# A change to a kernel

A Trainium2 kernel in Tile. Each change is traced through the code before it is run; then its result is given, and at the end why.

## The inputs

From the reference program:

~~~python
D_MODEL = 1024
BATCH = 1
SEQ = 256
DEPTH = 1
DEC_BATCH = 1
DEC_SEQ = 1024
PAST_LEN = 512
GRID_W = 64
D_MIX = D_MODEL
CHUNK = 128
N_DIR = 2
EPS = 1e-6
SSD_INNER = D_MIX // 2
SSD_HEAD_DIM = 64
SSD_HEADS = SSD_INNER // SSD_HEAD_DIM
SSD_GROUPS = 2
SSD_STATE = 128
SSD_CONV = 5
SSD_CONV_DIM = SSD_INNER + 2 * SSD_GROUPS * SSD_STATE
SGU_DIM = D_MIX // 4
SGU_HEADS = 4
SGU_HEAD_DIM = SGU_DIM // SGU_HEADS
S5_DIM = D_MIX // 4
S5_GROUP_CH = 16
S5_GROUPS = S5_DIM // S5_GROUP_CH
S5_STATE = 64
D_FF = 4 * D_MODEL
OFF_Z = 0
OFF_XBC = OFF_Z + SSD_INNER
OFF_DT = OFF_XBC + SSD_CONV_DIM
OFF_SGU = OFF_DT + N_DIR * SSD_HEADS
OFF_S5 = OFF_SGU + 2 * SGU_DIM
IN_DIM = OFF_S5 + S5_DIM
kernel_name = 'hybrid_ssd_sgu_s5_diffusion_step'
_first_inputs = setup_inputs
_narrow_inputs = setup_inputs
~~~

The reference program's inputs, by name, type and shape:

~~~text
x_prompt: float32 [1, 256, 1024]
x_sample: float32 [1, 1024, 1024]
state_ssd: float32 [1, 1, 2, 8, 64, 128]
state_s5_re: float32 [1, 1, 2, 16, 64]
state_s5_im: float32 [1, 1, 2, 16, 64]
c: float32 [1, 1024]
c_ctx: float32 [1024]
ada_w: float32 [1, 1024, 6144]
ada_b: float32 [1, 6144]
norm1_g: float32 [1, 1024]
norm2_g: float32 [1, 1024]
w_in: float32 [1, 1024, 2320]
ssd_conv_w: float32 [1, 5, 1024]
ssd_conv_b: float32 [1, 1024]
ssd_dt_bias: float32 [1, 2, 8]
ssd_a_log: float32 [1, 2, 8]
ssd_d: float32 [1, 8]
ssd_norm_g: float32 [1, 512]
sgu_norm_g: float32 [1, 256]
sgu_w: float32 [1, 4, 128, 128]
sgu_b: float32 [1, 4, 128]
s5_lambda_re: float32 [1, 2, 16, 64]
s5_lambda_im: float32 [1, 2, 16, 64]
s5_log_dt: float32 [1, 2, 16]
s5_b_re: float32 [1, 16, 64, 16]
s5_b_im: float32 [1, 16, 64, 16]
s5_c_re: float32 [1, 16, 16, 64]
s5_c_im: float32 [1, 16, 16, 64]
s5_d: float32 [1, 256]
s5_glu_w: float32 [1, 256, 256]
s5_glu_b: float32 [1, 256]
w_out: float32 [1, 1024, 1024]
ffn_w1: float32 [1, 1024, 4096]
ffn_w2: float32 [1, 4096, 1024]
final_norm_g: float32 [1024]
~~~

## The kernel

This version passes the check below. Parts that the changes do not touch are left out, as marked.

~~~python
import math
from contextlib import ExitStack, contextmanager
import numpy as np
import concourse.bass as bass
import concourse.tile as tile
from concourse import mybir
from concourse._compat import with_exitstack
F32 = mybir.dt.float32
F32R = mybir.dt.float32r
ACT = mybir.ActivationFunctionType
ALU = mybir.AluOpType
PSUM = bass.MemoryType.PSUM
DRAM = bass.MemoryType.DRAM
D = 1024
KD = 8
NCTX = 256
NLAT = 1024
NT = NCTX + NLAT
# ... lines 19 to 22 left out
XW = 1284
JP = 163
# ... lines 25 to 33 left out
def trunk_kernel(ctx: ExitStack, tc: tile.TileContext, I, O):
    nc = tc.nc
    V, S, G, T = nc.vector, nc.scalar, nc.gpsimd, nc.tensor
    def load(dst, src, eng=None):
        (eng or nc.sync).dma_start(out=dst, in_=src)
    def f32(ap):
        return ap.bitcast(F32)
    def tt(out, a, b, op, eng=V):
        eng.tensor_tensor(out=out, in0=a, in1=b, op=op)
    def stt(out, a, sc, b, op0, op1):
        V.scalar_tensor_tensor(out=out, in0=a, scalar=sc, in1=b, op0=op0, op1=op1)
    def act(out, in_, func, **kw):
        S.activation(out=out, in_=in_, func=func, **kw)
# ... lines 47 to 56 left out
    cst = ctx.enter_context(tc.tile_pool(name="cst", bufs=1))
    dram = ctx.enter_context(tc.tile_pool(name="dram", bufs=1, space=DRAM))
    big = ctx.enter_context(tc.tile_pool(name="big", bufs=1))
    wp = ctx.enter_context(tc.tile_pool(name="wp", bufs=2))
# ... lines 61 to 63 left out
    y_d = dram.tile([512, NT], F32, name="y_d")
# ... lines 65 to 73 left out
    pk1 = cst.tile([128, PK1_N], F32, name="pk1")
    load(pk1, I["pk1"])
    pk2 = cst.tile([128, PK2_N], F32, name="pk2")
    def field(name, pk3=None):
        t, tab = (pk1, PK1) if name in PK1 else (pk2, PK2) if name in PK2 else (pk3, PK3)
        o, shape = tab[name]
        n = int(np.prod(shape))
        v = t[:, o:o + n]
        if len(shape) == 2:
            v = v.rearrange("p (a b) -> p a b", a=shape[0])
        return v
    cT, adab, g1 = field("cT"), field("adab"), field("g1")
    g2, gf, ident, tri = field("g2"), field("gf"), field("ident"), field("tri")
    convw, convb, ssdg, sgug = field("convw"), field("convb"), field("ssdg"), field("sgug")
    glub, dtb, alog, dcol = field("glub"), field("dtb"), field("alog"), field("dcol")
    ones = cst.tile([128, 128], F32, name="ones")
    G.memset(ones, 1.0)
    epst = cst.tile([128, 1], F32, name="epst")
    G.memset(epst, EPS)
# ... lines 93 to 98 left out
    nega = cst.tile([128, 16], F32, name="nega")
    ps = ctx.enter_context(tc.tile_pool(name="ps", bufs=1, space=PSUM))
    psw = [None]
    @contextmanager
    def banks(name):
        with tc.tile_pool(name=name, bufs=1, space=PSUM) as psw[0]:
            yield
    psA = ExitStack()
    psA.enter_context(banks("psA"))
    def bank(tag, bufs=1):
        return (psw[0] if tag[0] == "w" else ps).tile([128, 512], F32, tag=tag, name=f"ps_{tag}", bufs=bufs)
    sc = cst.tile([128, 8, 32], F32, name="sc")
    V.memset(sc, 0.0)
    th = cst.tile([128, 8, 2], F32, name="thc")
    act(th, cT, ACT.Tanh, scale=0.5)
    stt(th, th, 1.0, cT, ALU.add, ALU.mult)
    V.tensor_scalar(out=sc[:, :, 0:2], in0=th, scalar1=0.5, scalar2=None, op0=ALU.mult)
    hi = [None] * 3
    lo = [None] * 3
    def big_tiles(t):
        n = TILES[t][1]
        hi[t] = big.tile([128, KD, n], F32R, tag=f"hi{t}", name=f"hi{t}")
        lo[t] = big.tile([128, KD, n], F32R, tag=f"lo{t}", name=f"lo{t}")
    def adaln(q, wtile, W=1024):
        n = W // 4
        J = n // 128
        pa = bank("ad")[:, 0:n]
        for k in range(8):
            w = wtile()
            load(w, I["ada_w"][k * 128:(k + 1) * 128, q * W:(q + 1) * W])
            for i in range(4):
                T.matmul(pa[32 * i:32 * i + 32, :], lhsT=sc[:, k, :],
                         rhs=w[:, i * n:(i + 1) * n], start=(k == 0), stop=(k == 7))
            if k < 7:
                yield
        rw = cst.tile([128, 256], F32, tag="adar", name="adar", bufs=1)[:, 0:n]
        S.copy(rw, pa)
        pt = bank("ad")[:, 0:n]
        for j in range(J):
            T.transpose(pt[:, j * 128:(j + 1) * 128], rw[:, j * 128:(j + 1) * 128], ident)
        cs = slice(q * 4 * J, (q + 1) * 4 * J)
        tt(mod[:, cs, :].rearrange("p (i j) s -> p i j s", i=4),
           pt.rearrange("p (j i z) -> p i j z", j=J, i=4)[:, :, :, 0:2],
           adab[:, cs].rearrange("p (i j) -> p i j", i=4).unsqueeze(3).to_broadcast([128, 4, J, 2]),
           ALU.add)
        yield
# ... lines 145 to 152 stand in the diff
        for j in range(nb):
            for i, q in enumerate(sq):
                T.matmul(p[:, j:j + 1], lhsT=q[:, j * 128:(j + 1) * 128], rhs=ones[:, 0:1],
                         start=(i == 0), stop=(i == len(sq) - 1))
        rstd(p[:, 0:nb], rt, d)
        p = bank(tag, bufs)
# ... lines 159 to 165 stand in the diff
        wh = wp.tile([128, 8, 128], F32R, tag="wh", name="wh", bufs=2)
        wl = wp.tile([128, 8, 128], F32R, tag="wl", name="wl", bufs=2)
        split(wh, wl, raw)
        return wh, wl
    def mm3(out, wh, wl, xh, xl, nk):
        for k in range(nk):
            T.matmul(out, lhsT=wh(k), rhs=xh(k), start=(k == 0), stop=False)
            T.matmul(out, lhsT=wh(k), rhs=xl(k), start=False, stop=False)
            T.matmul(out, lhsT=wl(k), rhs=xh(k), start=False, stop=(k == nk - 1))
    def proj_tile(t, w):
        p = bank("mm", 2)
        n = TILES[t][1]
        mm3(p[:, :n], lambda k: w[0][:, k, :], lambda k: w[1][:, k, :],
            lambda k: hi[t][:, k, :], lambda k: lo[t][:, k, :], KD)
        return p[:, :n]
    evp = ctx.enter_context(tc.tile_pool(name="evp", bufs=1))
    pcv = ctx.enter_context(tc.tile_pool(name="pcv", bufs=1))
    p1 = ctx.enter_context(tc.tile_pool(name="p1", bufs=1))
    def xbt(name, shape, dt=F32):
        return p1.tile(shape, dt, tag="xb", name=name, bufs=2)
    def cvt(name, shape, dt=F32):
        return pcv.tile(shape, dt, tag="cv", name=name, bufs=2)
    def ev(name, dt=F32):
        return evp.tile([128, 512], dt, tag="ev", name=name, bufs=7)
    BLK = [(t, o) for t in range(3) for o in range(0, TILES[t][1], 256)]
# ... lines 191 to 200 stand in the diff
        t, o = BLK[i]
        sq = []
        for j in range(4):
# ... lines 204 to 213 stand in the diff
            x = xb_[i][:, k]
            stt(x, x, gs1[:, k, s:s + 1], r, ALU.mult, ALU.mult)
            act(h, x, ACT.Identity, bias=mod[:, k, s:s + 1])
# ... lines 217 to 223 stand in the diff
            for _ in adaln(q, lambda: stage.pop(0)):
                pass
        stt(gs1, mod[:, 8:16, :], 1.0, g1.unsqueeze(2).to_broadcast([128, 8, 2]), ALU.add, ALU.mult)
    s5h0, s5dd = field("h0"), field("s5dd")
    s5rho = cst.tile([128, 16], F32, name="s5rho")
    s5fin = cst.tile([128, 2, 2, 8], F32, name="s5fin")
    def s5_tables(pool, tmp):
        def tl(name, shape=(128, 16)):
            return tmp.tile(list(shape), F32, name=name)
        R = {}
        c = pool.tile([128, 2, 8, 16], F32, name="s5c")
        bb = pool.tile([128, 2, 2, 8, 16], F32, name="bb")
        pwy = pool.tile([128, 2, 8, 2, 9], F32, name="pwy")
        pwx = pool.tile([128, 2, 8, 2, 8], F32, name="pwx")
        el = pool.tile([128, 2, 16, 17], F32, name="el")
        eh = pool.tile([128, 2, 16, 9], F32, name="eh")
        pk3 = tmp.tile([128, PK3_N], F32, name="pk3")
        load(pk3, I["pk3"])
        lre, lim, st = field("lamre", pk3), field("lamim", pk3), tl("step")
# ... lines 243 to 248 stand in the diff
        mag = tl("mag")
        act(mag, xr_, ACT.Exp)
        k = tl("kk")
        V.tensor_scalar(out=k, in0=xi, scalar1=1.0 / TWO_PI, scalar2=MAGIC, op0=ALU.mult, op1=ALU.add)
        V.tensor_scalar(out=k, in0=k, scalar1=-MAGIC, scalar2=None, op0=ALU.add)
        for cc in (PI_HI, PI_MID, PI_LO):
            stt(xi, k, -cc, xi, ALU.mult, ALU.add)
        PI_F = float(np.nextafter(np.float32(math.pi), np.float32(0)))
        V.tensor_scalar(out=xi, in0=xi, scalar1=-PI_F, scalar2=PI_F, op0=ALU.max, op1=ALU.min)
        xc = tl("xc_")
        V.tensor_scalar(out=xc, in0=xi, scalar1=math.pi / 2, scalar2=None, op0=ALU.is_gt)
        V.tensor_scalar(out=xc, in0=xc, scalar1=-TWO_PI, scalar2=math.pi / 2, op0=ALU.mult, op1=ALU.add)
        tt(xc, xc, xi, ALU.add)
        V.tensor_scalar(out=xc, in0=xc, scalar1=-PI_F, scalar2=PI_F, op0=ALU.max, op1=ALU.min)
        ph = tmp.tile([128, 2, 16], F32, name="ph")
        act(ph[:, 0], xc, ACT.Sin)
        act(ph[:, 1], xi, ACT.Sin)
        lb = tmp.tile([128, 2, 16], F32, name="lb")
        for i in range(2):
            tt(lb[:, i], ph[:, i], mag, ALU.mult)
        t1, t2 = tl("t1_"), tl("t2_")
        tt(t1, lre, lre, ALU.mult)
        tt(t2, lim, lim, ALU.mult)
        tt(t1, t1, t2, ALU.add)
        inv = tl("inv")
        V.reciprocal(out=inv, in_=t1)
        nr = tl("nr")
        V.tensor_scalar(out=nr, in0=lb[:, 0], scalar1=-1.0, scalar2=None, op0=ALU.add)
        cf = tmp.tile([128, 2, 16], F32, name="cf")
        tt(t1, nr, lre, ALU.mult)
        tt(t2, lb[:, 1], lim, ALU.mult)
        tt(t1, t1, t2, ALU.add)
        tt(cf[:, 0], t1, inv, ALU.mult)
        tt(t1, lb[:, 1], lre, ALU.mult)
        tt(t2, nr, lim, ALU.mult)
        tt(t1, t1, t2, ALU.subtract)
        tt(cf[:, 1], t1, inv, ALU.mult)
        ta = tmp.tile([128, 2, 8, 16], F32, name="ta_")
        tb = tmp.tile([128, 2, 8, 16], F32, name="tb_")
        for d in range(2):
            cfr = [cf[:, i, d * 8:(d + 1) * 8].unsqueeze(2).to_broadcast([128, 8, 16]) for i in range(2)]
            cmul(bb[:, 0, d], bb[:, 1, d], cfr[0], cfr[1], b[:, 0], b[:, 1], ta[:, 0], tb[:, 0], V)
        V.tensor_copy(out=c[:, 0], in_=c0[:, 0])
        V.tensor_scalar(out=c[:, 1], in0=c0[:, 1], scalar1=-1.0, scalar2=None, op0=ALU.mult)
        pw = tmp.tile([128, 2, 16, 9], F32, name="pw")
# ... lines 294 to 310 left out
        act(s5rho, xr_, ACT.Exp, scale=8.0)
# ... lines 312 to 316 left out
        for i in range(3):
            dst = el[:, :, :, 1] if i == 2 else u[1 + i]
            cmul(dst[:, 0], dst[:, 1], src[:, 0], src[:, 1], src[:, 0], src[:, 1], g1_, g2_, G)
            src = dst
        for tab, top in ((el, 16), (eh, 8)):
            G.memset(tab[:, 0, :, 0:1], 1.0)
            G.memset(tab[:, 1, :, 0:1], 0.0)
            if tab is eh:
                for i in range(2):
                    G.tensor_copy(out=eh[:, i, :, 1:2], in_=el[:, i, :, 16:17])
            m = 1
            while m < top:
                bc = [tab[:, i, :, m:m + 1].to_broadcast([128, 16, m]) for i in range(2)]
                cmul(tab[:, 0, :, m + 1:2 * m + 1], tab[:, 1, :, m + 1:2 * m + 1],
                     tab[:, 0, :, 1:m + 1], tab[:, 1, :, 1:m + 1], bc[0], bc[1],
                     gp1[:, :, 0:m], gp2[:, :, 0:m], G)
# ... lines 333 to 335 left out
    def s5_prep(pool, R, gp, pk, bds):
        E = G
# ... lines 338 to 349 left out
        for par in range(2):
            for i in range(2):
                S.copy(yz[i * 64:(i + 1) * 64, par, :],
                       Y[par * 64:(par + 1) * 64, i].rearrange("p d k c -> p (d k c)"))
        load(yc_d[gp], yz.rearrange("p a n -> p (a n)"), nc.scalar)
        AB = wp.tile([128, 8, 128], F32, tag="wraw", name="AB", bufs=2).rearrange("p a b -> p (a b)")
# ... lines 356 to 365 left out
        px = bank("w", 5)
        for d in range(2):
            for i in range(2):
                T.transpose(px[:, (d * 2 + i) * 128:(d * 2 + i + 1) * 128],
                            X[:, i, d].rearrange("p k c -> p (k c)"), ident)
        xT_ = pool.tile([128, 512], F32, tag="xT_", name="xT_", bufs=1)
        S.copy(xT_, px)
        load(xt_d[gp], xT_, nc.scalar)
        bd = bds[gp % 2]
        for par in range(2):
            G.tensor_copy(out=bd[par * 64:(par + 1) * 64, :, :, par * 16:(par + 1) * 16],
# ... lines 377 to 391 left out
        cmul(o[0], o[1], L[0], L[1], H[0], H[1], ea, eb, G)
        for i in range(2):
            G.tensor_copy(out=Et[:, i, :, 161:162], in_=dg(eh, i)[:, :, 8:9])
        S.copy(Et[:, :, :, 0:33], Et[:, :, :, 33:66])
        S.copy(Et[:, :, :, 162:196], Et[:, :, :, 33:67])
        load(et_d[gp], Et.rearrange("p a b c -> p (a b c)"), nc.scalar)
    def s5_taps(pool, pk, hf):
        kt = pool.tile([128, 240], F32, tag="kt", name="kt", bufs=1)
        S.copy(kt[:, 112:240], pk[:, 0:128])
        S.copy(kt[:, 0:112], pk[:, 128:240])
        tt(kt[:, 112:128], kt[:, 112:128], pk[:, 240:256], ALU.add)
        for tau in range(8):
            load(kt_d[hf * 8:(hf + 1) * 8, tau].rearrange("g c n -> g c n"), kt[:, (7 - tau) * 16:(7 - tau) * 16 + 128], nc.scalar)
    def s5_prep_all(pool, R):
        bds = [pool.tile([128, 2, 2, 32], F32, name=f"bd{i}") for i in range(2)]
        for z in bds:
            G.memset(z, 0.0)
        for hf in range(2):
            pk = bank("w", 5)
            for a in range(4):
                s5_prep(pool, R, hf * 4 + a, pk, bds)
                if a < 3:
                    yield
            s5_taps(pool, pk, hf)
            yield
    def s5_in_start(m):
        us = cvt("us", [128, 8, JP])
        for pad in (0, 33, 162):
            G.memset(us[:, :, pad:pad + 1], 0.0)
        return us
    def s5_in_tile(t, w, us):
        p = proj_tile(t, w)
        if t == 0:
            S.copy(us[:, :, 1:33], p.rearrange("p (j t) -> p t j", t=8))
        else:
            S.copy(us[:, :, 34:162].rearrange("p t (w j) -> p t w j", j=2)[:, :, :, t - 1],
# ... lines 428 to 431 left out
    def s5_main(pool, gp, s5zm):
# ... lines 433 to 443 left out
        for d in range(2):
# ... lines 445 to 450 left out
            if d == 0:
                e_ = [Et[:, i, 0, 0:JP] for i in range(2)]
            else:
                e_ = [Et[:, i, 1, 33:196][:, ::-1] for i in range(2)]
            eb_ = [z.unsqueeze(1).to_broadcast([128, 2, JP]) for z in e_]
# ... lines 456 to 473 left out
            hb = pool.tile([128, 2, JP], F32, tag="hb", name="hb", bufs=2)
            tt(ha, Gt, eb_[0], ALU.mult, G)
            tt(hb, Gt, eb_[1], ALU.mult, G)
            at = 32 if d == 0 else 1
            for par in range(2):
                rs = slice(par * 64, (par + 1) * 64)
                tt(Ht[0:64, par, :], ha[rs, 0], hb[rs, 1], ALU.subtract, G)
                tt(Ht[64:128, par, :], ha[rs, 1], hb[rs, 0], ALU.add, G)
                for i in range(2):
                    S.copy(s5fin[rs, i, d, gp:gp + 1], Ht[i * 64:(i + 1) * 64, par, at:at + 1])
            Hs.append(Ht)
        yield
        py = bank("w", 5)
        y2 = pool.tile([128, 2, 161], F32, tag="y2", name="y2", bufs=2)
        for par in range(2):
            o = py[:, par * 161:(par + 1) * 161]
# ... lines 490 to 497 left out
    def s5_glu():
        gw = ev("gw").rearrange("p (k m) -> p k m", k=2)
# ... lines 500 to 507 left out
        for m in range(2):
# ... lines 509 to 511 left out
            for t0, tn in ((0, 3), (3, 3), (6, 2)):
                pg = bank("mm", 2)[:, 0:tn * 161]
# ... lines 514 to 516 left out
                sg = ev("sg")[:, 0:tn * 161]
# ... lines 518 to 525 left out
    sguw = ev("sguw").rearrange("p (h q) -> p h q", h=4)
    load(sguw, I["sguwT"], nc.scalar)
    sgub = ev("sgub")[:, 0:256].rearrange("p (a q) -> p a q", a=2)
# ... lines 529 to 536 left out
            raw = wp.tile([128, 8, 128], F32, tag="wraw", name="wraw", bufs=2)
# ... lines 538 to 545 left out
    def vdt(c, wv):
        t = 0 if c < 2 else (1 if c < 6 else 2)
        o = c * 128 - TILES[t][0]
        p = bank("mm", 2)
        mm3(p[:, :272], lambda k: hi[t][:, k, o:o + 128], lambda k: lo[t][:, k, o:o + 128],
            lambda k: wv[k // 4][0][:, k % 4, :], lambda k: wv[k // 4][1][:, k % 4, :], KD)
        if c % 5 == 0:
            va.append(xbt("va", [128, 5, 256]))
        S.copy(va[c // 5][:, c % 5, :], p[:, 0:256])
        V.tensor_copy(out=dtr[:, c, :], in_=p[:, 256:272])
    def sgu_mix():
        for v in va:
            act(v, v, ACT.Gelu_apprx_tanh)
        for c in range(NCH):
            vq = ev("vq")[:, 0:256]
            act(vq, va[c // 5][:, c % 5, :], ACT.Square, accum_out=vss[:, c:c + 1])
        rstd(vss, vr, 256)
        for c in range(NCH):
            v = va[c // 5][:, c % 5, :]
            V.tensor_scalar(out=v, in0=v, scalar1=vr[:, c:c + 1], scalar2=None, op0=ALU.mult)
            pm = bank("mm", 2)
# ... lines 567 to 569 left out
            mx = ev("vq")[:, 0:256].rearrange("p (a b) -> p a b", a=2)
            for a in range(2):
                stt(mx[:, a, :], pm[:, a * 128:(a + 1) * 128], sgug[:, a:a + 1], sgub[:, a, :], ALU.mult, ALU.add)
# ... lines 573 to 577 left out
    def dt_chain():
        def small(name, shape):
            t_ = ev(name)[:, 0:160]
            return t_.rearrange("p (a b) -> p a b", a=shape[1])
        x = small("dtx", [128, NCH, 16])
        tt(x, dtr, dtb.unsqueeze(1).to_broadcast([128, NCH, 16]), ALU.add)
        e = small("dte", [128, NCH, 16])
        act(e, x, ACT.Abs)
        act(e, e, ACT.Exp, scale=-1.0)
        u1 = small("dtu", [128, NCH, 16])
        V.tensor_scalar(out=u1, in0=e, scalar1=1.0, scalar2=None, op0=ALU.add)
        ln = small("dtl", [128, NCH, 16])
        act(ln, u1, ACT.Ln)
        V.tensor_scalar(out=u1, in0=u1, scalar1=-1.0, scalar2=None, op0=ALU.add)
        iz = small("dtz", [128, NCH, 16])
        V.tensor_scalar(out=iz, in0=u1, scalar1=0.0, scalar2=None, op0=ALU.is_equal)
        tt(ln, ln, iz, ALU.add)
        tt(u1, u1, iz, ALU.add)
        V.reciprocal(out=u1, in_=u1)
# ... lines 597 to 602 left out
        for d in range(2):
            tt(dta[:, d, :].rearrange("p (c h) -> p c h", h=8), DTD[:, d, :].rearrange("p (c h) -> p c h", h=8),
               nega[:, d * 8:(d + 1) * 8].unsqueeze(1).to_broadcast([128, NCH, 8]), ALU.mult)
        pc = bank("ad")
# ... lines 607 to 609 left out
        S.copy(col[:, 0], pc[:, 0:80])
        act(col[:, 1], pc[:, 80:160], ACT.Copy, scale=-1.0)
        act(wdec.rearrange("p d c -> p (d c)"), pc[:, 160:320], ACT.Exp)
        tt(wdec[:, 1], wdec[:, 1], DTD[:, 1], ALU.mult)
        act(dtot.rearrange("p d c -> p (d c)"), pc[:, 320:480], ACT.Exp)
        pr = bank("ad")
        for d in range(2):
            T.matmul(pr[0:80, d * 128:(d + 1) * 128], lhsT=dta[:, d, :], rhs=tri[:, d, :], start=True, stop=True)
        rws = ev("rws")[:, 0:256].rearrange("p (d q) -> p d q", d=2)
        S.copy(rws[0:80, :, :].rearrange("p d q -> p (d q)"), pr[0:80, 0:256])
        load(rows_d.rearrange("d c q -> c d q"), rws[0:80, :, :])
    def u_slab(m):
        w = wslab(I["w_in"][:, 1552 + m * 128:1552 + (m + 1) * 128])
        for t, (t0, n) in enumerate(TILES):
            p = proj_tile(t, w)
            us = ev("ue")[:, :n]
            act(us, p, ACT.Gelu_apprx_tanh)
            load(u_d[m * 128:(m + 1) * 128, t0:t0 + n], us, nc.scalar)
    def z_slab(m):
        w = wslab(I["w_in"][:, m * 128:(m + 1) * 128])
        for t, (t0, n) in enumerate(TILES):
            p = proj_tile(t, w)
            zs = ev("ze")[:, :n]
            act(zs, p, ACT.Tanh, scale=0.5)
            stt(zs, zs, 1.0, p, ALU.add, ALU.mult)
            load(z_d[m * 128:(m + 1) * 128, t0:t0 + n], zs)
    def xbc_slab(m):
        w = wslab(I["w_in"][:, 512 + m * 128:512 + (m + 1) * 128])
        xr = cvt("xr", [128, XW + 4])
        G.memset(xr[:, 0:2], 0.0)
        G.memset(xr[:, 258:262], 0.0)
        G.memset(xr[:, 1286:1288], 0.0)
        for t, (t0, n) in enumerate(TILES):
            p = proj_tile(t, w)
            o = 2 + t0 + (4 if t else 0)
            S.copy(xr[:, o:o + n], p)
        acc = xbt("xbc", [128, XW])
        act(acc, xr[:, 0:XW], ACT.Identity, scale=cwh[:, m, 0:1], bias=cbh[:, m:m + 1])
        for j in range(1, 5):
            stt(acc, xr[:, j:j + XW], cwh[:, m, j:j + 1], acc, ALU.mult, ALU.add)
        th = xr[:, 0:XW]
        act(th, acc, ACT.Tanh)
        act(th, th, ACT.Identity, bias=ones[:, 0:1])
        tt(acc, th, acc, ALU.mult, G)
        g, a = (m // 2, m % 2) if m < 4 else (m % 2, m // 2)
        load(xbc_d[g, a], acc)
    def ssd_group(pool, g):
# ... lines 657 to 663 stand in the diff
            return t[:, d, c * 8 + g * 4:c * 8 + g * 4 + 4]
        def tok_major(xc):
            pt = bank("wa", 2)
            for a in range(3):
                T.transpose(pt[:, a * 128:(a + 1) * 128], xc[:, a], ident)
            bt = pool.tile([128, 128], F32, tag="bt", name="bt", bufs=2)
            S.copy(bt, pt[:, 256:384])
            return pt[:, 0:256].rearrange("p (h e) -> p h e", h=4), bt, pt[:, 384:512]
        def new_state(tag, bufs, d, c, px, bt, h, name):
            xw = pool.tile([128, 4, 64], F32, tag="xw", name="xw", bufs=2)
            tt(xw, px, scal(wdec, d, c).unsqueeze(2).to_broadcast([128, 4, 64]), ALU.mult, V if d else G)
            pst = bank("ws")[:, 0:256]
            T.matmul(pst, lhsT=bt, rhs=xw.rearrange("p h e -> p (h e)"), start=True, stop=True)
            hn = pool.tile([128, 256], F32, tag=tag, name=name, bufs=bufs)
            if h is None:
                S.copy(hn, pst)
            else:
                v4 = lambda z: z.rearrange("p (h e) -> p h e", h=4)
                tt(v4(hn), v4(h), scal(dtot, d, c).unsqueeze(2).to_broadcast([128, 4, 64]), ALU.mult, G)
                tt(hn, hn, pst, ALU.add)
            return hn
        def init(d, tag, bufs):
            h = pool.tile([128, 256], F32, tag=tag, name="h0", bufs=bufs)
            load(h, I["ssd0"][:, d * 512 + g * 256:d * 512 + (g + 1) * 256])
            return h
        def right():
            px, bt, _ = tok_major(chunk_xbc(1, 3))
# ... lines 691 to 697 stand in the diff
            for c in range(9, 2, -1):
                px, bt, _ = tok_major(chunk_xbc(c, 3))
                hb[c - 1] = new_state(f"hb{g}", 9, 1, c, px, bt, hb[c], "hb")
                yield
        def outputs():
            hf = None
            for c in range(NCH):
                if c == 2:
                    load(O["ssdo"][:, g * 256:(g + 1) * 256], hf)
                    hf = init(0, "hf", 2)
                xc = chunk_xbc(c, 4)
# ... lines 709 to 715 stand in the diff
                for hh in range(4):
                    act(rb[:, 1, hh], rb[:, 1, hh], ACT.Identity, bias=cbk[:, hh:hh + 1])
                    stt(rb[:, 1, hh], rb[:, 0, hh], cf[:, hh:hh + 1], rb[:, 1, hh], ALU.subtract, ALU.min)
                act(rb[:, 1], rb[:, 1], ACT.Exp)
                px, bt, pcb = tok_major(xc)
                T.matmul(pcb, lhsT=xc[:, 2], rhs=xc[:, 3], start=True, stop=True)
                cm = pool.tile([128, 2, 128], F32, tag="cm", name="cm", bufs=2)
                tt(cm, pcb.unsqueeze(1).to_broadcast([128, 2, 128]), tri[:, 0:2], ALU.mult)
                for d, E in ((0, V), (1, G)):
                    tt(rb[:, d], rb[:, 1], cm[:, d].unsqueeze(1).to_broadcast([128, 4, 128]), ALU.mult, E)
                xd = pool.tile([128, 2, 4, 64], F32, tag="xd", name="xd", bufs=2)
                tt(xd, px.unsqueeze(1).to_broadcast([128, 2, 4, 64]),
                   DTD[:, :, c * 8 + g * 4:c * 8 + g * 4 + 4].unsqueeze(3).to_broadcast([128, 2, 4, 64]), ALU.mult)
                py = bank("wb", 2)[:, 0:256].rearrange("p (a q) -> p a q", a=2)
                for a in range(2):
                    T.matmul(py[:, a, :], lhsT=diagd[:, 2 * g + a, :], rhs=xc[:, a], start=True, stop=False)
                    for d in range(2):
                        for par in range(2):
                            T.matmul(py[par * 64:(par + 1) * 64, a, :], lhsT=xd[:, d, 2 * a + par],
                                     rhs=rb[:, d, 2 * a + par], start=False, stop=(d == 1))
                hs_ = (hf, hb[c])
                dirs = [d for d in range(2) if hs_[d] is not None]
                po = bank("wb", 2).rearrange("p (d a q) -> p d a q", d=2, a=2)
                for d in dirs:
                    for a in range(2):
# ... lines 741 to 751 stand in the diff
        return right(), outputs()
    gate1, sh2, gate2 = mod[:, 16:24, :], mod[:, 24:32, :], mod[:, 40:48, :]
    def mixed_tile(t):
        t0, n = TILES[t]
        big_tiles(t)
        sq = ev("sq")[:, :n]
        yg = []
        for k in range(4):
            y, z = ev("y")[:, :n], ev("z")[:, :n]
            load(y, y_d[k * 128:(k + 1) * 128, t0:t0 + n])
            load(z, z_d[k * 128:(k + 1) * 128, t0:t0 + n])
            stt(y, z, 0.5, y, ALU.mult, ALU.mult)
            act(z if k else sq, y, ACT.Square)
            if k:
                tt(sq, sq, z, ALU.add, G)
            yg.append(y)
        for k in range(2):
            u, mx = ev("u")[:, :n], ev("mx")[:, :n]
            load(u, u_d[k * 128:(k + 1) * 128, t0:t0 + n])
            load(mx, mix_d[k * 128:(k + 1) * 128, t0:t0 + n])
            tt(u, u, mx, ALU.mult)
            split(hi[t][:, 4 + k, :], lo[t][:, 4 + k, :], u)
        for k in range(2):
            m5 = ev("m5")[:, :n]
            load(m5, m5_d[k * 128:(k + 1) * 128, t0:t0 + n])
# ... lines 777 to 783 stand in the diff
    def acc_tile(m):
        a = (cvt if m < 2 else xbt if m < 4 else p2t)("acc", [128, NT])
        load(a, I["xT"][m * 128:(m + 1) * 128, :], nc.sync)
        return a
    def out_slab(m, tiles):
        w = wslab(I["w_out"][:, m * 128:(m + 1) * 128])
        for t in tiles:
            p = proj_tile(t, w)
            t0, n = TILES[t]
            a = acc[m][:, t0:t0 + n]
            s = STREAM[t]
            stt(a, p, gate1[:, m, s:s + 1], a, ALU.mult, ALU.add)
    with tc.tile_pool(name="pv", bufs=1) as pv, tc.tile_pool(name="p5", bufs=1) as p5, ExitStack() as stk:
        px = stk.enter_context(tc.tile_pool(name="px", bufs=1))
        x_block(0, px)
        with tc.tile_pool(name="p5t", bufs=1) as p5t:
            R5 = s5_tables(p5, p5t)
        p5w = stk.enter_context(tc.tile_pool(name="p5w", bufs=1))
        r = x_stats(0)
        wv = [v_weights(pv, 0)]
        ada_norm1()
        wv.append(v_weights(pv, 1))
        x_norm(0, r)
        x_block(1, px)
        x_block(2, px)
        w5 = [wslab(I["w_in"][:, 2064 + m * 128:2192 + m * 128], nc.scalar) for m in range(2)]
        us = [s5_in_start(m) for m in range(2)]
        x_block(3, px)
# ... lines 812 to 821 stand in the diff
            if i % 2 == 0:
                for m in range(2):
                    s5_in_tile(i // 2, w5[m], us[m])
        for m in range(2):
            s5_in_store(m, us[m])
# ... lines 827 to 834 stand in the diff
        V.memset(s5zm, 1.0)
        for pad in (0, 33, 162):
            V.memset(s5zm[:, :, pad:pad + 1], 0.0)
        prev = None
        for gp in range(8):
            cur = s5_main(p5m, gp, s5zm)
            next(cur)
            if prev:
                next(prev, None)
            prev = cur
        next(prev, None)
    load(O["s5o"].rearrange("r p d g -> p r d g"), s5fin)
    for m in (0, 1, 4, 6):
        xbc_slab(m)
    dt_chain()
    for m in range(2):
        u_slab(m)
    psA.close()
    with tc.tile_pool(name="pd", bufs=1) as pd, banks("psB"):
        diagd = pd.tile([128, 4, 128], F32, name="diagd")
        for i in range(4):
            G.tensor_scalar(out=diagd[:, i], in0=ident, scalar1=dcol[:, i:i + 1], scalar2=None, op0=ALU.mult)
        (right0, out0), (right1, out1) = [ssd_group(pd, g) for g in range(2)]
        ada = (x for q in range(4, 12) for x in adaln(q, lambda: pd.tile([128, 512], F32, tag="aw", name="aw", bufs=2), 512))
        def step(n):
            for _ in range(n):
                next(ada, None)
        def drain(g):
            for _ in g:
                pass
        drain(right0)
# ... lines 866 to 876 stand in the diff
        s5_glu()
        acc = []
        ow = iter(())
        for c, _ in enumerate(out1):
# ... lines 881 to 888 stand in the diff
            out_slab(m, (0, 1))
    p2 = ctx.enter_context(tc.tile_pool(name="p2", bufs=1))
    ctx.enter_context(banks("psC"))
    def p2t(name, shape):
# ... lines 893 to 907 stand in the diff
        big_tiles(t)
        for k in range(KD):
            tm = ev("tm")[:, :n]
            stt(tm, acc[k][:, t0:t0 + n], gs2[:, k, s:s + 1], r, ALU.mult, ALU.mult)
            act(hi[t][:, k, :], tm, ACT.Identity, bias=sh2[:, k, s:s + 1])
            stt(lo[t][:, k, :], tm, sh2[:, k, s:s + 1], f32(hi[t][:, k, :]), ALU.add, ALU.subtract)
    acc += [acc_tile(m) for m in range(4, KD)]
    mixed_tile(2)
    for m in range(4, 8):
        out_slab(m, (0, 1))
    for t in (0, 1):
        norm2_apply(t, norm2_stats(t))
    for m in range(8):
        out_slab(m, (2,))
    def ffn1_start(i):
        w = wslab(I["w1"][:, i * 128:(i + 1) * 128])
        hh = p2.tile([128, NT], F32R, tag="hh", name="hh", bufs=2)
        hl = p2.tile([128, NT], F32R, tag="hl", name="hl", bufs=2)
        return w, hh, hl
    def ffn1(h, tiles):
        w, hh, hl = h
        for t in tiles:
            t0, n = TILES[t]
            p = proj_tile(t, w)
            r = ev("rl")[:, :n]
            act(r, p, ACT.Relu)
            act(r, r, ACT.Square)
            split(hh[:, t0:t0 + n], hl[:, t0:t0 + n], r)
    def w2_rows(i):
        raw = wp.tile([128, 8, 128], F32, tag="wraw", name="wraw", bufs=2).rearrange("p a b -> p (a b)")
        load(raw, I["w2"][i * 128:(i + 1) * 128, :])
        wh = p2.tile([128, D], F32R, tag="w2h", name="w2h", bufs=2)
        wl = p2.tile([128, D], F32R, tag="w2l", name="w2l", bufs=2)
        split(wh, wl, raw)
        return wh, wl
    def ffn2(hw, m, t0, n):
        p = bank("w", 5)[:, :n]
        sl = slice(m * 128, (m + 1) * 128)
        for j, (h, w) in enumerate(hw):
            xh, xl = h[1][:, t0:t0 + n], h[2][:, t0:t0 + n]
            T.matmul(p, lhsT=w[0][:, sl], rhs=xh, start=(j == 0), stop=False)
            T.matmul(p, lhsT=w[0][:, sl], rhs=xl, start=False, stop=False)
            T.matmul(p, lhsT=w[1][:, sl], rhs=xh, start=False, stop=(j == len(hw) - 1))
        a = acc[m][:, t0:t0 + n]
        s = int(t0 >= NCTX)
        stt(a, p, gate2[:, m, s:s + 1], a, ALU.mult, ALU.add)
    def final_norm(t0):
        tags = [("hi0", "lo0"), ("hi1", "hi1"), ("lo1", "lo1"), ("hi2", "hi2"), ("lo2", "lo2")][t0 // 256]
        last = t0 == NT - 256
        if t0:
            z = big.tile([128, 2, KD, 256], F32, tag=tags[0], name="fin")
            sq, o = z[:, 0], z[:, 1]
        else:
            sq, o = [big.tile([128, KD, 256], F32, tag=g_, name="fin") for g_ in tags]
        for k in range(KD):
            act(sq[:, k], acc[k][:, t0:t0 + 256], ACT.Square)
            if last and k:
                tt(sq[:, 0], sq[:, 0], sq[:, k], ALU.add)
# ... lines 966 to 972 stand in the diff
                act(o[:, k], x, ACT.Copy, scale=gk)
                tt(o[:, k], o[:, k], r, ALU.mult, G)
            else:
                stt(o[:, k], x, gk, r, ALU.mult, ALU.mult)
            if k % 2:
                load(O["yT"][(k - 1) * 128:(k + 1) * 128, t0:t0 + 256].rearrange("(a p) n -> p a n", p=128), o[:, k - 1:k + 1])
    NF = DFF // 128
    hs = [ffn1_start(i) for i in range(2)]
    r = norm2_stats(2)
    ffn1(hs[0], (0, 1))
    norm2_apply(2, r)
    ffn1(hs[1], (0, 1))
    for h in hs:
        ffn1(h, (2,))
    for i in range(NF - 2):
        w = w2_rows(i)
        for m in range(8):
            for t0, n in TILES:
                ffn2([(hs[0], w)], m, t0, n)
        hs = [hs[1], ffn1_start(i + 2)]
        ffn1(hs[1], (0, 1, 2))
    hw = [(hs[j], w2_rows(NF - 2 + j)) for j in range(2)]
    for t0 in range(0, NT, 256):
        for m in range(8):
            ffn2(hw, m, t0, 256)
        if t0:
            final_norm(t0 - 256)
    final_norm(NT - 256)
_OUT = {"yT": (D, NT), "ssdo": (128, 1024), "s5o": (2, 128, 2, 8)}
def _pack(fields):
    tab, o = {}, 0
    for n, shape in fields:
# ... lines 1005 to 1014 stand in the diff
    def col(v, n):
        return v.reshape(n, 128).T
    def sg(v):
        return v.reshape(2, 8, 2, 64).transpose(2, 3, 0, 1).reshape(128, 16)
    def sb(v):
        return v.reshape(8, 2, 64, 16).transpose(1, 2, 0, 3).reshape(128, 8, 16)
    k, q = np.arange(128)[:, None], np.arange(128)[None, :]
    tri = np.stack([k <= q, k >= q, k > q, k < q], axis=1).astype(np.float32)
    def rows(v):
        return np.broadcast_to(v.reshape(1, -1), (128, v.size))
    P = dict(
        cT=np.stack([f["c_ctx"], f["c"][0]], axis=-1).reshape(8, 128, 2).transpose(1, 0, 2),
        adab=col(f["ada_b"][0], 48), g1=col(f["norm1_g"][0], 8), g2=col(f["norm2_g"][0], 8),
        gf=col(f["final_norm_g"], 8),
        convw=f["ssd_conv_w"][0].T.reshape(8, 128, 5).transpose(1, 0, 2), convb=col(f["ssd_conv_b"][0], 8),
        dtb=rows(f["ssd_dt_bias"][0]), alog=rows(f["ssd_a_log"][0]),
        dcol=np.repeat(f["ssd_d"][0].reshape(4, 2).T, 64, axis=0), ssdg=col(f["ssd_norm_g"][0], 4),
        sgug=col(f["sgu_norm_g"][0], 2), glub=col(f["s5_glu_b"][0], 2),
        lamre=sg(f["s5_lambda_re"][0]), lamim=sg(f["s5_lambda_im"][0]),
        logdt=np.repeat(f["s5_log_dt"][0].reshape(2, 8, 2).transpose(2, 0, 1).reshape(2, 16), 64, axis=0),
        h0=np.stack([sg(f["state_s5_re"][0, 0]), sg(f["state_s5_im"][0, 0])], axis=1),
        b5=np.stack([sb(f["s5_b_re"][0]), sb(f["s5_b_im"][0])], axis=1),
        c5=np.stack([sb(f["s5_c_re"][0].transpose(0, 2, 1)), sb(f["s5_c_im"][0].transpose(0, 2, 1))], axis=1),
        s5dd=np.tile(f["s5_d"][0].reshape(16, 16).T, (8, 1)),
        ident=np.eye(128, dtype=np.float32), tri=tri,
    )
    def pack(tab):
        return np.concatenate([np.ascontiguousarray(P[n]).reshape(128, -1) for n in tab], axis=1)
    A = dict(
        xT=np.concatenate([f["x_prompt"][0], f["x_sample"][0]], axis=0).T,
        pk1=pack(PK1), pk2=pack(PK2), pk3=pack(PK3),
        ada_w=f["ada_w"][0], w_in=f["w_in"][0], w_out=f["w_out"][0], w1=f["ffn_w1"][0], w2=f["ffn_w2"][0],
        sguwT=f["sgu_w"][0].transpose(2, 0, 1), sgub=f["sgu_b"][0], gluw=f["s5_glu_w"][0],
        ssd0=f["state_ssd"][0, 0].transpose(3, 0, 1, 2).reshape(128, 1024),
    )
    return {n: np.ascontiguousarray(v) for n, v in A.items()}
def unlayout(r):
    yT = np.asarray(r["yT"]).T
    ssd = np.asarray(r["ssdo"]).reshape(128, 2, 8, 64).transpose(1, 2, 3, 0)
    s5 = np.asarray(r["s5o"]).reshape(2, 2, 64, 2, 8).transpose(0, 3, 4, 1, 2).reshape(2, 2, 16, 64)
    return (np.ascontiguousarray(yT[None, :NCTX]), np.ascontiguousarray(yT[None, NCTX:]),
            np.ascontiguousarray(ssd[None, None]), np.ascontiguousarray(s5[0][None, None]),
            np.ascontiguousarray(s5[1][None, None]))
def kernel(**inputs):
    import concourse.bacc as _bacc
# ... lines 1060 to 1063 left out
    I = {n: nc.dram_tensor(n, a.shape, mybir.dt.from_np(a.dtype), kind="ExternalInput").ap() for n, a in arrays.items()}
# ... lines 1065 to 1069 left out
~~~

## The check

Each version is built for the chip and then run in the instruction-level simulator with its race detector on. The run must end, and the outputs must be finite and agree with the reference within bounds. A version can fail by a data race, a semaphore race, a deadlock, NaN or inf, wrong values, a read of memory that it has not written, or a refusal by the build. The simulator fills memory that was never written with NaN and refuses most reads of bytes that still belong to an earlier tile. Tile gives a tile its slot at its first write; tiles of one tag take their slots in the order in which the code first writes them, while other ready work may be reordered; a deadlock over slots is found when the kernel is built.

## Change 1, to the kernel above

~~~diff
--- before.py
+++ after.py
@@ -145,8 +145,7 @@
     def rstd(pss_ap, r_ap, n):
         act(r_ap, pss_ap, ACT.Sqrt, scale=1.0 / n, bias=epst)
         V.reciprocal(out=r_ap, in_=r_ap)
-    def rows_rstd(sq, r, d, tag="ad", bufs=1):
-        n = r.shape[-1]
+    def rows_rstd(sq, n, d, tag="ad", bufs=1):
         nb = n // 128
         rt = cst.tile([128, 4], F32, tag="rt", name="rt", bufs=3)[:, 0:nb]
         p = bank(tag, bufs)
@@ -159,7 +158,7 @@
         for j in range(nb):
             T.matmul(p[:, j * 128:(j + 1) * 128], lhsT=rt[:, j:j + 1].to_broadcast([128, 128]), rhs=ident,
                      start=True, stop=True)
-        S.copy(r, p[:, 0:n])
+        return p[:, 0:n]
     def wslab(src, eng=None):
         raw = wp.tile([128, 8, 128], F32, tag="wraw", name="wraw", bufs=2)
         load(raw, src.rearrange("(k p) m -> p k m", p=128), eng)
@@ -191,10 +190,11 @@
     xb_ = []
     def x_block(i, px):
         t, o = BLK[i]
-        if o == 0:
-            big_tiles(t)
+        if i == 2:
+            x = big.tile([128, KD, 256], F32, tag="hi2", name="x2")
+        else:
+            x = px.tile([128, KD, 256], F32, tag="x", name="x", bufs=2)
         c0 = TILES[t][0] + o
-        x = px.tile([128, KD, 256], F32, tag="x", name="x", bufs=2)
         load(x, I["xT"].rearrange("(k p) n -> p k n", p=128)[:, :, c0:c0 + 256])
         xb_.append(x)
     def x_stats(i):
@@ -204,10 +204,12 @@
             sq.append(ev("sq").rearrange("p (a n) -> p a n", a=2))
             act(sq[j], xb_[i][:, 2 * j:2 * j + 2], ACT.Square)
         r = ev("r")[:, 0:256]
-        rows_rstd([q[:, a] for q in sq for a in range(2)], r, D)
+        S.copy(r, rows_rstd([q[:, a] for q in sq for a in range(2)], 256, D))
         return r
     def x_norm(i, r):
         t, o = BLK[i]
+        if o == 0:
+            big_tiles(t)
         s = STREAM[t]
         for k in range(KD):
             h, l = hi[t][:, k, o:o + 256], lo[t][:, k, o:o + 256]
@@ -217,7 +219,7 @@
             stt(l, x, mod[:, k, s:s + 1], f32(h), ALU.add, ALU.subtract)
     def ada_norm1():
         stage = []
-        for tag in ("hi1", "lo1", "hi2", "lo2"):
+        for tag in ("hi2", "lo2", "hi1", "lo1"):
             st_ = big.tile([128, 4, 1024], F32, tag=tag, name="adaw")
             stage += [st_[:, i, :] for i in range(4)]
         for q in (1, 0):
@@ -243,6 +245,8 @@
         b = field("b5", pk3).rearrange("p r (g c) -> p r g c", g=8)
         c0 = field("c5", pk3).rearrange("p r (g c) -> p r g c", g=8)
         act(st, field("logdt", pk3), ACT.Exp)
+        act(nega, alog, ACT.Exp)
+        V.tensor_scalar(out=nega, in0=nega, scalar1=-1.0, scalar2=None, op0=ALU.mult)
         xr_, xi = tl("xr_"), tl("xi_")
         tt(xr_, lre, st, ALU.mult)
         tt(xi, lim, st, ALU.mult)
@@ -657,7 +661,7 @@
         hb = {1: None}
         def chunk_xbc(c, n):
             o = xoff(c)
-            xc = pool.tile([128, n, 128], F32, tag=f"xc{n}", name="xc", bufs=2)
+            xc = pool.tile([128, 4, 128], F32, tag="xc", name="xc", bufs=3)[:, 0:n]
             load(xc, xbc_d[g, 0:n, :, o:o + 128].rearrange("a p n -> p a n"))
             return xc
         def scal(t, d, c):
@@ -691,7 +695,7 @@
             hb[0] = new_state(f"hb{g}", 9, 1, 1, px, bt, None, "hb")
             yield
             px, bt, _ = tok_major(chunk_xbc(0, 3))
-            hbf = new_state("hbf", 1, 1, 0, px, bt, hb[0], "hbf")
+            hbf = new_state("hf", 2, 1, 0, px, bt, hb[0], "hbf")
             load(O["ssdo"][:, 512 + g * 256:512 + (g + 1) * 256], hbf)
             hb[9] = init(1, f"hb{g}", 9)
             yield
@@ -709,7 +713,7 @@
                 rb = pool.tile([128, 2, 4, 128], F32, tag="rb", name="rb", bufs=3)
                 load(rb, rows_d[:, c * 8 + g * 4:c * 8 + g * 4 + 4, :].partition_broadcast(128))
                 cf, cbk = scal(col, 0, c), scal(col, 1, c)
-                er = pool.tile([128, 2, 2, 128], F32, tag="er", name="er", bufs=2)
+                er = pool.tile([128, 2, 2, 128], F32, tag="er", name="er", bufs=3)
                 for par in range(2):
                     rs = slice(par * 64, (par + 1) * 64)
                     act(er[rs], rb[rs].rearrange("p d (a e) q -> p d a e q", e=2)[:, :, :, par], ACT.Exp)
@@ -741,11 +745,10 @@
                         T.matmul(po[:, d, a], lhsT=hs_[d][:, a * 128:(a + 1) * 128], rhs=xc[:, 3], start=True, stop=True)
                 ds = slice(dirs[0], dirs[-1] + 1)
                 tt(er[:, ds], po[:, ds], er[:, ds], ALU.mult)
-                e_ = er[:, dirs[0]]
-                tt(e_, e_, py, ALU.add)
+                tt(cm, er[:, dirs[0]], py, ALU.add)
                 if len(dirs) == 2:
-                    tt(e_, e_, er[:, 1], ALU.add, G)
-                load(y_d[g * 256:(g + 1) * 256].rearrange("(a p) n -> p a n", p=128)[:, :, c * 128:(c + 1) * 128], e_)
+                    tt(cm, cm, er[:, 1], ALU.add, G)
+                load(y_d[g * 256:(g + 1) * 256].rearrange("(a p) n -> p a n", p=128)[:, :, c * 128:(c + 1) * 128], cm)
                 if c < NCH - 1:
                     hf = new_state("hf", 2, 0, c, xd[:, 0], bt, hf, "hf")
                 yield
@@ -777,7 +780,7 @@
             act(hi[t][:, 6 + k, :], m5, ACT.Copy, scale=0.5)
             stt(lo[t][:, 6 + k, :], m5, 0.5, f32(hi[t][:, 6 + k, :]), ALU.mult, ALU.subtract)
         r = ev("r")[:, :n]
-        rows_rstd([sq], r, 512, *(("mm", 2) if t < 2 else ("ad", 1)))
+        S.copy(r, rows_rstd([sq], n, 512, *(("mm", 2) if t < 2 else ("ad", 1))))
         for k in range(4):
             stt(yg[k], yg[k], ssdg[:, k:k + 1], r, ALU.mult, ALU.mult)
             split(hi[t][:, k, :], lo[t][:, k, :], yg[k])
@@ -812,10 +815,12 @@
         x_block(4, px)
         load(pk2, I["pk2"])
         prep = s5_prep_all(p5w, R5)
+        rs = {i: x_stats(i) for i in (1, 2)}
         for i in range(1, 5):
-            x_norm(i, x_stats(i))
+            x_norm(i, rs[i])
             next(prep)
-            next(prep)
+            if i < 3:
+                rs[i + 2] = x_stats(i + 2)
         for i in range(5):
             for c in (2 * i, 2 * i + 1):
                 vdt(c, wv)
@@ -827,8 +832,8 @@
         V.tensor_scalar(out=cwh, in0=convw, scalar1=0.5, scalar2=None, op0=ALU.mult)
         V.tensor_scalar(out=cbh, in0=convb, scalar1=0.5, scalar2=None, op0=ALU.mult)
         V.tensor_scalar(out=glubh, in0=glub, scalar1=0.5, scalar2=None, op0=ALU.mult)
-        act(nega, alog, ACT.Exp)
-        V.tensor_scalar(out=nega, in0=nega, scalar1=-1.0, scalar2=None, op0=ALU.mult)
+        for _ in prep:
+            pass
         sgu_mix()
     with tc.tile_pool(name="p5m", bufs=1) as p5m:
         s5zm = p5m.tile([128, 2, JP], F32, name="s5zm")
@@ -866,11 +871,10 @@
         for m in (2, 3, 5, 7):
             xbc_slab(m)
         for c, _ in enumerate(out0):
-            step(6)
+            step(3)
             if c >= 5:
                 next(right1, None)
                 next(right1, None)
-        step(4)
         drain(right1)
         z_slab(0)
         z_slab(1)
@@ -881,8 +885,10 @@
             if c == 0:
                 z_slab(2)
                 z_slab(3)
+            step(4)
             if c in (2, 6):
                 mixed_tile(c // 4)
+        step(64)
         stt(gs2, mod[:, 32:40, :], 1.0, g2.unsqueeze(2).to_broadcast([128, 8, 2]), ALU.add, ALU.mult)
         acc = [acc_tile(m) for m in range(4)]
         for m in range(4):
@@ -893,15 +899,15 @@
         return p2.tile(shape, F32, tag="acc", name=name, bufs=4)
     def norm2_stats(t):
         t0, n = TILES[t]
-        tot = ev("sq")[:, :n]
-        act(tot, acc[0][:, t0:t0 + n], ACT.Square)
-        for k in range(1, KD):
-            sq = ev("sq")[:, :n]
+        ring = [p2.tile([128, 2, 512], F32, tag="w2l", name="sqa", bufs=2)[:, i, :n] for i in (0, 1)]
+        ring += [p2.tile([128, 2, 512], F32, tag="w2l", name="sq", bufs=2)[:, i, :n] for i in (0, 1)]
+        tot = ring[0]
+        for k in range(KD):
+            sq = ring[1 + k % 3] if k else tot
             act(sq, acc[k][:, t0:t0 + n], ACT.Square)
-            tt(tot, tot, sq, ALU.add, G)
-        r = ev("r")[:, :n]
-        rows_rstd([tot], r, D)
-        return r
+            if k:
+                tt(tot, tot, sq, ALU.add, G)
+        return rows_rstd([tot], n, D)
     def norm2_apply(t, r):
         t0, n = TILES[t]
         s = STREAM[t]
@@ -966,7 +972,7 @@
             elif k % 2:
                 tt(sq[:, k - 1], sq[:, k - 1], sq[:, k], ALU.add, G)
         r = ev("r")[:, 0:256]
-        rows_rstd([sq[:, k] for k in ((0,) if last else range(0, KD, 2))], r, D)
+        S.copy(r, rows_rstd([sq[:, k] for k in ((0,) if last else range(0, KD, 2))], 256, D))
         for k in range(KD):
             x, gk = acc[k][:, t0:t0 + 256], gf[:, k:k + 1]
             if k in (2, 5, 7):
@@ -1005,10 +1011,10 @@
         tab[n] = (o, shape)
         o += int(np.prod(shape))
     return tab, o
-PK1, PK1_N = _pack([("cT", (8, 2)), ("adab", (48,)), ("g1", (8,)), ("h0", (2, 16)), ("ident", (128,))])
+PK1, PK1_N = _pack([("cT", (8, 2)), ("adab", (48,)), ("g1", (8,)), ("h0", (2, 16)), ("alog", (16,)), ("ident", (128,))])
 PK3, PK3_N = _pack([("lamre", (16,)), ("lamim", (16,)), ("logdt", (16,)), ("b5", (2, 128)), ("c5", (2, 128))])
 PK2, PK2_N = _pack([("g2", (8,)), ("gf", (8,)), ("tri", (4, 128)), ("convw", (8, 5)), ("convb", (8,)),
-                    ("ssdg", (4,)), ("sgug", (2,)), ("glub", (2,)), ("dtb", (16,)), ("alog", (16,)),
+                    ("ssdg", (4,)), ("sgug", (2,)), ("glub", (2,)), ("dtb", (16,)),
                     ("dcol", (4,)), ("s5dd", (16,))])
 def layout(inp):
     f = {k: np.asarray(v) for k, v in inp.items()}
~~~

### Trace

1. Hunks in the diff's order.
 - `rows_rstd`: takes `n`, returns the PSUM slice `p[:, 0:n]` (tags "ad"/"mm") instead of copying it.
 - `x_block`: block 2 goes to `big` tag "hi2"; the others stay in `px` tag "x", bufs 2. `big_tiles` moves to `x_norm`.
 - `x_stats`: copies the returned slice into `r`.
 - `ada_norm1`: stage tags reordered to hi2, lo2, hi1, lo1.
 - `s5_tables`: computes `nega`.
 - `chunk_xbc`: one tag "xc", bufs 3. `hbf` joins tag "hf". `er` gets bufs 3.
 - The y sum goes into `cm` instead of `er`.
 - `mixed_tile` and `final_norm`: the copy is now outside `rows_rstd`.
 - Block loop: stats run two ahead, one `next(prep)` per trip; the rest of `prep` is drained before `sgu_mix`.
 - `step(6)`/`step(4)` become `step(3)`, `step(4)`, `step(64)`.
 - `norm2_stats`: squares in `p2` tag "w2l"; returns PSUM.
 - `alog` moves from PK2 to PK1.

2. `rows_rstd`. Is the first `p` still needed when the second is taken? `rstd(p[:, 0:nb], rt, d)` is its last read, and the broadcast matmuls read only `rt` and `ident`. At n = 512 the return covers one whole bank. The three copying callers use `S.copy(r, ...)`, an SBUF write from PSUM that ScalarE may do.

3. `norm2_apply` now has `stt(tm, acc..., gs2..., r, ...)` with `r` in PSUM. `stt` runs on VectorE. The Trainium skill's PSUM page allows at most one PSUM tensor input per VectorE instruction; `acc` is SBUF and `gs2` is a pointer scalar. Is the single "ad" slot wanted again before the read? Between `r = norm2_stats(2)` and `norm2_apply(2, r)` stands only `ffn1(hs[0], (0, 1))`, whose `proj_tile` uses `bank("mm", 2)`. In the loop over t = 0, 1, each apply comes before the next stats. This closes.

4. Tag "hi2". First writes in code order: the adaw stage, then x2, then `big_tiles(2)` at `x_norm(3)`, since BLK[3] = (2, 0). The stage tile is popped for q = 1 and finished inside `ada_norm1`, before `x_block(2)`. x2's last reader is `x_norm(2)`, before `x_norm(3)`. x2 is 8 × 256 × 4 = 8192 bytes against the tag's 16384. Tag "x": x3 follows x0 (done at `x_norm(0)`), and x4 follows x1. The load of x4 is written before `x_norm(1)`, but `x_stats(1)` and `x_norm(1)` do not need x4, so the slot is freed by ready work.

5. Tag "ev", 7 slots, counted from `x_stats(1)`: squares 1-4, r1 = 5, squares 6-9, r2 = 10. After `x_norm(1)`: squares 11-14, r3 = 15. Tile 12 is the one that wants slot 5, and r1 is dead by then. After `x_norm(2)`: squares 16-19, r4 = 20; tile 17 wants r2's slot, dead too. No cycle here.

6. `prep` yields four times per `hf`. Four `next` calls end just after `s5_taps` of hf 0, so no "w" bank stays open over the `vdt` loop. `for _ in prep` runs hf 1 to its end while `p5w` is still open, and before `s5_main`. Some of the body of `s5_prep` is left out; the printed lines give no conflict.

7. `nega`/`alog`. `nega` is a `cst` tile made before `s5_tables`; `alog` now resolves to `pk1`, loaded at the start. `_pack` recomputes offsets, and `pack(PK1)` fills the same order from `P`. The columns move by 16 floats one way and back, so `cst` does not grow.

8. SSD group. "xc" goes from 2×1536 + 2×2048 = 7168 to 3×2048 = 6144 bytes, `er` gains 2048, and the two 1024-byte `hbf` and freed xc amounts offset it: no growth. Is "hf" short when `right1` interleaves with `out0`? After trip c = 5 one hf is live; `hbf` takes the other slot, is stored, and is dead before c = 6 writes its new state. `cm` is [128, 2, 128], the same as `py`; its earlier readers, the two `rb` products, are ordered by Tile. With one direction, `er[:, dirs[0]]` is the scaled half. Closed.

9. Steps. Each `adaln` yields 7 + 1 times, over 8 values of q: 64. New: 30 in `out0`, then up to 40 in `out1`, then `step(64)`, so `mod` is complete before `gs2` and `gate1`. `mixed_tile(0)` and `(1)` use "mm", as t < 2, so the open "ad" accumulation is not in their way.

10. `norm2_stats`. The line is `ring = [p2.tile([128, 2, 512], F32, tag="w2l", name="sqa", bufs=2)[:, i, :n] for i in (0, 1)]`. How many tiles does it make? The `p2.tile(...)` call sits inside the comprehension's element, so it runs once per i. The `ring +=` line does the same. That makes four tiles: A = ring[0], B = ring[1], C = ring[2], E = ring[3], each using one half, on a tag with two slots of 4096 bytes.

11. First trips of its loop, for `norm2_stats(0)`:
 - k = 0: `act` writes `tot` = A. Slot one is taken.
 - k = 1: 1 + 1 % 3 = 2, C is written. Slot two is taken. `tt(tot, tot, sq, ...)` reads C and A.
 - k = 2: 1 + 2 % 3 = 3, E is written for the first time and needs a slot.

 Can A be free? `tot` is updated up to k = 7 and read by `rows_rstd([tot], n, D)`. Can C be free? Indices for k = 3..7 are 1, 2, 3, 1, 2, so C is written and read again at k = 4 and k = 7.

12. Could reordering rescue it by running C's later uses first? The k = 4 add into `tot` follows the k = 3 and k = 2 adds through `tot`, and the k = 2 add reads E. So A's release and C's release both wait on E's first write, which waits on one of those releases. B, at k = 3, stands behind E in the same way. No other instruction can free a slot: `w2_rows`, the other user of "w2l", is written later. The cycle holds on every schedule.

13. Could the shared name or the two halves make A and B one tile? Elsewhere `ev("sq")` is called repeatedly with one name and each call is a separate tile (four are live in `x_stats`), so the name does not merge them.

14. Weighing. Steps 2 to 9 leave no fault in the printed lines. Steps 10 to 12 give a certain slot cycle at the first `norm2_stats(0)`: two slots, both held, a third tile wanted at k = 2. The forecast is a deadlock found while the kernel is built.

Verdict before the run: it deadlocks (chance of passing: 4 in 100).

### Result

The version deadlocked.

~~~text
DeadlockException: Deadlock detected!
Tile sq_6398 (needed by I-6402, InstActivation from kernel.py::46) is waiting for a slot of tag 'w2l' of pool 'p2' (bufs=2); all of that tag's slots are held by sq_6397, sqa_6395.
Tile wraw_7265 (needed by I-7266, InstDMACopy from kernel.py::38) is waiting for a slot of tag 'wraw' (without tag= or offset=, a tile's tag is its name) of pool 'wp' (bufs=2); all of that tag's slots are held by wraw_7041, wraw_7167.
Tile wh_7169 (needed by I-7171, InstActivation from kernel.py::46) is waiting for a slot of tag 'wh' (without tag= or offset=, a tile's tag is its name) of pool 'wp' (bufs=2); all of that tag's slots are held by wh_6781, wh_6789.
If the tiles on a line above must be live at the same time, raise bufs= for their tag or give some of them another tag.
  line 1072, in kernel: with _tile.TileContext(nc, schedule_with_timeline_sim=True) as tc:
~~~

## Trying a fix

Steps 10 to 12 found this. In the message, `sqa_6395` is `tot`, `sq_6397` is the k = 1 square, and `sq_6398` is the k = 2 square refused by `bufs=2`. The waits on `wraw` and `wh` belong to later FFN code queued behind it.

~~~diff
--- before.py
+++ after.py
@@ -900,6 +900,7 @@
     def norm2_stats(t):
         t0, n = TILES[t]
-        ring = [p2.tile([128, 2, 512], F32, tag="w2l", name="sqa", bufs=2)[:, i, :n] for i in (0, 1)]
-        ring += [p2.tile([128, 2, 512], F32, tag="w2l", name="sq", bufs=2)[:, i, :n] for i in (0, 1)]
+        sqa = p2.tile([128, 2, 512], F32, tag="w2l", name="sqa", bufs=2)
+        sqb = p2.tile([128, 2, 512], F32, tag="w2l", name="sq", bufs=2)
+        ring = [z[:, i, :n] for z in (sqa, sqb) for i in (0, 1)]
         tot = ring[0]
         for k in range(KD):
~~~

Two tiles now supply all four halves, exactly the two slots of `w2l`, with no added space. Index 0 stays the running sum and indices 2, 3, 1 rotate in separate halves, ordered by their reads and writes. For the `w2l` slots, each later `norm2_stats` call, and the first two `w2_rows` calls, wait only for finished sums. The remaining risk is a second fault that the build stopped short of, such as in the PSUM-held `r` across `ffn1` or in the reordered preparation; the trace found none. Chance of passing: 88 in 100.

The patched version passed the check.

The run confirms that two tiles carry all four halves and that no second fault stood behind the deadlock in this check; the patched version was not run on a chip. The patch cures the fault, adds no order and gives up no part of the change. The other hunks passed together with it, and none was tested alone. The printed lines show no second place to mend.

## Why change 1 failed

The rule comes from the check's text: a tile takes a slot at its first write, so the tiles of one tag that must be live together may not outnumber its `bufs`. Every run of the `tile()` call makes another tile, even when only half of it is used. Before the change these squares were `ev` tiles on a tag with seven slots, and besides `tot` each square died at its own add.

On a chip. The build stops while the instructions are being ordered, so no program exists and nothing reaches a chip.

The trace in hindsight. The forecast was right, and steps 10 to 12 decided it. Step 5 miscounts the free slots of "ev": `sguw` and `sgub` are `ev` tiles made before the block loop, `sgub` is read only in `sgu_mix` as far as printed, and `sguw` likely is too, so about five slots turn over and "Tile 12 is the one that wants slot 5" does not hold. Its "No cycle here" still stands, because the matmuls of `rows_rstd` read the four squares before each `r` is written, r1 is dead before the squares of block 3, and r2 before those of block 4. Step 6 rested partly on left-out lines of `s5_prep`. The patched version keeps the rest of the change and passed, so the doubts of steps 3 to 9 did not show in this check.

To carry over. When a change makes buffers, whole or in parts, in a loop or a comprehension, count how often the `tile()` call itself runs, then compare the tiles that must be live at once with `bufs` of the tag.
